# A change to a kernel

A Trainium2 kernel in raw Bass. Each change is traced through the code before it is run; then its result is given, and at the end why.

## The inputs

From the reference program:

~~~python
D_MODEL = 1024
BATCH = 1
SEQ = 256
DEPTH = 2
N_HEADS = 8
HEAD_DIM = 64
ATTN_WIDTH = 512
ROPE_DIM = 16
ROPE_THETA = 500000.0
IDX_HEADS = 8
IDX_DIM = 32
IDX_ROPE_DIM = 8
TOPK_MAX = 256
Q_BLOCK = 128
POOL_GROUPS = 4
POOL_GROUP_DIM = 128
POOL_WIDTH = 512
POOL_WINDOWS = (2, 4, 8, 16)
D_FF = 2816
N_EXPERTS = 8
TOP_K_EXPERTS = 2
D_FF_EXPERT = 3584
N_DENSE = (DEPTH + 1) // 2
N_MOE = DEPTH // 2
EPS = 1e-6
IN_SPLIT_SIZES = (ATTN_WIDTH, ATTN_WIDTH, ATTN_WIDTH, IDX_HEADS * IDX_DIM, IDX_DIM, IDX_HEADS, POOL_WIDTH, D_MODEL, D_MODEL)
IN_WIDTH = 4392
kernel_name = 'hybrid_dsa_pool_moe_block'
_drawn_inputs = setup_inputs
def setup_inputs(seed: int = 0) -> dict:
    key = jax.random.key(seed)
    ks = jax.random.split(key, 20)
    def nrm(k, shape, scale):
        return jax.random.normal(k, shape, jnp.float32) * scale
    return {
        'x': nrm(ks[0], (BATCH, SEQ, D_MODEL), 1.0),
        'mix_norm': 1.0 + nrm(ks[1], (DEPTH, D_MODEL), 0.02),
        'w_in': nrm(ks[2], (DEPTH, D_MODEL, IN_WIDTH), D_MODEL ** -0.5),
        'q_norm': 1.0 + nrm(ks[3], (DEPTH, HEAD_DIM), 0.02),
        'k_norm': 1.0 + nrm(ks[4], (DEPTH, HEAD_DIM), 0.02),
        'w_pool': nrm(ks[5], (DEPTH, POOL_GROUPS, POOL_GROUP_DIM, POOL_GROUP_DIM), POOL_GROUP_DIM ** -0.5),
        'pool_scale': 1.0 + nrm(ks[6], (DEPTH, POOL_WIDTH), 0.1),
        'w_attn_proj': nrm(ks[7], (DEPTH, ATTN_WIDTH, D_MODEL), ATTN_WIDTH ** -0.5),
        'w_pool_proj': nrm(ks[8], (DEPTH, POOL_WIDTH, D_MODEL), POOL_WIDTH ** -0.5),
        'w_out': nrm(ks[9], (DEPTH, D_MODEL, D_MODEL), D_MODEL ** -0.5),
        'ffn_norm': 1.0 + nrm(ks[10], (DEPTH, D_MODEL), 0.02),
        'dense_w1': nrm(ks[11], (N_DENSE, D_MODEL, D_FF), D_MODEL ** -0.5),
        'dense_w3': nrm(ks[12], (N_DENSE, D_MODEL, D_FF), D_MODEL ** -0.5),
        'dense_w2': nrm(ks[13], (N_DENSE, D_FF, D_MODEL), D_FF ** -0.5),
        'moe_router': nrm(ks[14], (N_MOE, D_MODEL, N_EXPERTS), D_MODEL ** -0.5),
        'moe_w1': nrm(ks[15], (N_MOE, N_EXPERTS, D_MODEL, D_FF_EXPERT), D_MODEL ** -0.5),
        'moe_w3': nrm(ks[16], (N_MOE, N_EXPERTS, D_MODEL, D_FF_EXPERT), D_MODEL ** -0.5),
        'moe_w2': nrm(ks[17], (N_MOE, N_EXPERTS, D_FF_EXPERT, D_MODEL), D_FF_EXPERT ** -0.5),
    }
def setup_inputs(seed=0):
    import zlib
    import numpy as np
    out = dict(_drawn_inputs(seed))
    spreads = {}
    factors = {'q_norm': 4.132, 'k_norm': 2.883}
    for name, (base, spread) in spreads.items():
        noise = np.random.default_rng([zlib.crc32(name.encode()), seed]).standard_normal(out[name].shape)
        drawn = base * np.exp(spread * noise) if base else spread * noise
        out[name] = __import__('jax').numpy.asarray(drawn.astype(out[name].dtype))
    for name, factor in factors.items():
        out[name] = (out[name] * factor).astype(out[name].dtype)
    return out
~~~

## The kernel

This version passes the check below. Parts that the changes do not touch are left out, as marked.

~~~python
from contextlib import ExitStack
import numpy as np
import concourse.bass as bass
from concourse import mybir
F32 = mybir.dt.float32
FR = mybir.dt.float32r
I32 = mybir.dt.int32
U32 = mybir.dt.uint32
ALU = mybir.AluOpType
ACT = mybir.ActivationFunctionType
AX = mybir.AxisListType
P = 128
D = 1024
S = 256
TT = S // P
KC = D // P
# ... lines 17 to 24 left out
E = 8
# ... lines 26 to 36 left out
NB_D = FF // 256
NB_E = FFE // 512
KC_D = FF // P
KC_E = FFE // P
ZCOL = [0, 512, 1024, 1832, 3368, 3880, 2344, 2856]
ZQ, ZK, ZV, ZU, ZGP, ZGA = 0, 1, 2, 3, 4, 6
NZ = 1 + len(ZCOL)
MIX_CHUNKS = 2 + 2 * len(ZCOL) + 4 + 4
DENSE0 = MIX_CHUNKS
LAYER1 = DENSE0 + 2 * NB_D + KC_D
MOE0 = LAYER1 + MIX_CHUNKS
# ... lines 48 to 53 left out
def chunk_words(c):
    m = c - (LAYER1 if c >= LAYER1 else 0)
    if m < 2:
        return (KC // 2) * IDXW
    if DENSE0 + 2 * NB_D <= c < LAYER1:
        return HALF
    return FULL
def build(nc, A, out):
    with ExitStack() as ctx:
        def sb(name, shape, dt=F32, where=ctx):
            return where.enter_context(nc.sbuf_tensor(name, shape, dt))
        def sem(name):
            return ctx.enter_context(nc.semaphore(name))
        cst = sb("shape_constants", [P, C_END])
        pcol = sb("param_columns", [P, 40])
# ... lines 69 to 78 left out
        X = sb("x_residual", [P, TT, D])
        hThi = sb("hT_hi", [P, KC, S], FR)
# ... lines 81 to 129 left out
        hehi, helo = hThi[:, :, 0:P], hTlo[:, :, 0:P]
# ... lines 131 to 145 left out
        egate = sb("gate_in_earlier_job", [P, 2, TT], F32, moe)
        rowg = sb("row_to_gather", [P, 2 * TT], U32, moe)
        pick = sb("overflow_pick", [P, NJ - E, E], F32, moe)
        past = sb("past_first_job", [P, TT, E], F32, moe)
        rowe = sb("row_by_expert", [P, TT, E], F32, moe)
        rowc = sb("row_picked", [P, 2, TT, E], F32, moe)
        rowf = sb("row_of_choice_f", [P, 2 * TT], F32, moe)
        rowu = sb("row_of_choice", [P, 2 * TT], U32, moe)
# ... lines 154 to 161 left out
        m0 = sb("mask_first", [P, TT, E], F32, moe)
        m1 = sb("mask_second", [P, TT, E], F32, moe)
# ... lines 164 to 175 left out
        sb("late_hidden", [P, D], F32, late)
        xn = sb("x_scaled_rows", [P, TT, D], F32, late)
        yg = [[y0[:, t, :] for t in range(TT)], [xg[:], ysb[:]]]
        late.close()
        xslot = nc.dram_tensor("x_by_slot", (NJ * P, D), F32).ap()
        yslot = nc.dram_tensor("y_by_slot", (NJ * P, D), F32).ap()
        bank = [ctx.enter_context(nc.psum_tensor(f"bank{i}", [P, 512], F32)) for i in range(8)]
        s_x = [sem(f"x_half_loaded{i}") for i in range(2)]
        s_cst = sem("identity_loaded")
        s_cst2 = sem("constants_loaded")
        s_par = sem("params_loaded")
        s_gn = sem("gains_loaded")
        s_wrl = sem("router_loaded")
        s_pool = [sem(f"pool_weights_loaded{i}") for i in range(2)]
        s_ld = [sem(f"chunk_loaded{i}") for i in range(2 * SLOTS)]
        s_hi = sem("chunk_hi")
        s_lo = sem("chunk_lo")
        s_use = sem("chunk_used")
        s_prt = sem("paramsT_done")
        s_pcol = sem("param_columns_ready")
        s_sq = sem("sumsq_done")
        s_ms = sem("meansq_done")
        s_rms = sem("rms_done")
        s_rs = sem("rstd_ready")
        s_lgs = sem("logits_in_sbuf")
        s_gp = sem("pool_branch_gated")
        s_tr = sem("transposed")
        s_thi = sem("hT_hi_done")
        s_tlo = sem("hT_lo_done")
        s_za = sem("z_evac_act")
        s_idx = sem("index_ready")
        s_idxT = sem("indexT_done")
        s_idxs = sem("indexT_in_sbuf")
        s_dot = sem("index_dots_done")
        s_rel = sem("relu_done")
        s_sc = sem("scores_done")
        s_qms = sem("qk_meansq")
        s_qrm = sem("qk_rms")
        s_qk = sem("qk_roped")
        s_qkT = sem("qkT_done")
        s_qks = sem("qkT_in_sbuf")
        s_lg = sem("qk_products")
        s_mx = sem("row_max_ready")
        s_ex = sem("exp_done")
        s_pt = sem("probsT_done")
        s_pta = sem("probsT_evac_act")
        s_ptd = sem("probsT_evac_dve")
        s_pv = sem("pv_done")
        s_ao = sem("attn_out_ready")
        s_aT = sem("aT_done")
        s_ahi = sem("aT_hi_done")
        s_alo = sem("aT_lo_done")
        s_df = sem("pool_diff_done")
        s_dfs = sem("pool_diff_in_sbuf")
        s_pp = sem("pool_mixed_done")
        s_phi = sem("pT_hi_done")
# ... lines 232 to 244 left out
        s_lt = sem("router_logitsT_in_sbuf")
        s_r0 = sem("first_slot_rstd_done")
        s_rsj = sem("first_slot_rstd_in_sbuf")
        s_rl = sem("router_logits_done")
        s_gd = sem("gate_diff")
        s_ge = sem("gate_exp")
        s_mk = sem("expert_mask_ready")
        s_pos = sem("positions_done")
        s_tab = sem("job_table_ready")
        s_sel = sem("select_ready")
        s_g = sem("gather_done")
        s_ghi = sem("gather_hi")
        s_glo = sem("gather_lo")
        s_xz = sem("slots_filled")
        s_xn = sem("x_scaled")
        s_row = sem("rows_ready")
        s_xsc = sem("x_rows_in_slots")
        s_xg = sem("x_slots_loaded")
        s_ys = sem("y_slots_stored")
        s_yg = [sem(f"y_rows_gathered_{j}") for j in range(2 * TT)]
        m_si = sem("moe_silu_done")
        m_hm = sem("moe_hidden_done")
        m_ft = sem("moe_hiddenT_done")
        m_fhi = sem("moe_hiddenT_hi")
        m_flo = sem("moe_hiddenT_lo")
        m_y = sem("moe_y_in_sbuf")
        s_go = sem("earlier_y_rows_stored")
        s_idr = sem("identity_ready")
        s_rg = sem("rows_to_gather_ready")
        s_st = sem("last_selectT_done")
        s_sts = sem("last_selectT_in_sbuf")
        s_yl = sem("last_y_half_done")
        s_yhi = sem("last_y_in_sbuf")
        s_sca = sem("last_y_scattered")
        m_xa = sem("moe_x_added")
        s_dve = sem("dve_step")
        s_act = sem("act_step")
        s_out = sem("out_stored")
        block = ctx.enter_context(nc.Block())
        @block.sync
        def _(sp):
            def load(c, parts, dyn=0):
                if not (isinstance(dyn, int) and c < SLOTS):
                    sp.wait_ge(s_lo, dyn * SLOTS + (c - SLOTS + 1))
                for dst, src in parts:
                    sp.dma_start(dst, src).then_inc(s_ld[c % SLOTS], 16)
            def k_halves(c, w, rows, col, width):
                t = raw[:, c % SLOTS, 0:4 * width].rearrange("p (k n) -> p k n", n=width)
                v = w[rows:rows + 512, col:col + width].rearrange("(k p) n -> p k n", p=P)
                return [(t[:, 0:2], v[:, 0:2]), (t[:, 2:4], v[:, 2:4])]
            def up_pair(c, w1, w3, half, col):
                t = raw[:, c % SLOTS, :].rearrange("p (k n) -> p k n", n=512)
                rows = slice(half * 512, half * 512 + 512)
                return [(t[:, :, 256 * j:256 * j + 256],
                         w[rows, col].rearrange("(k p) n -> p k n", p=P)) for j, w in enumerate((w1, w3))]
            def down_row(c, w2, row):
                t = raw[:, c % SLOTS, 0:HALF]
                return [(t[:, 512 * j:512 * j + 512], w2[row, 512 * j:512 * j + 512]) for j in range(2)]
            def mixer_loads(l, c):
# ... lines 304 to 309 left out
                def fill_one(c):
                    if FILL0 <= c < FILL0 + len(fill):
# ... lines 312 to 314 left out
                        sp.dma_start(fill[c - FILL0], X[:, c % 2, :]).then_inc(s_xz, 16)
                fill = [xslot[P * j:P * j + P, :] for j in range(NJ)] + [yslot[P * j:P * j + P, :] for j in range(E - 1, NJ)]
                for q, col in enumerate(ZCOL):
# ... lines 318 to 335 left out
            for nh in range(2):
                sp.dma_start(X[:, :, 512 * nh:512 * nh + 512], A["x"][0, :, 512 * nh:512 * nh + 512].rearrange(
                    "(t p) d -> p t d", p=P)).then_inc(s_x[nh], 16)
            for l in range(2):
                base = l * LAYER1
# ... lines 341 to 402 left out
            sp.nop().then_inc(s_go, 1)
            for nh in range(2):
                for t in range(TT):
                    sp.wait_ge(m_xa, 2 * TT + TT * nh + t + 1)
                    sp.dma_start(out[0, t * P:t * P + P, 512 * nh:512 * nh + 512], X[:, t, 512 * nh:512 * nh + 512]
# ... lines 408 to 410 left out
        def _(pool):
            for l in range(2):
                if l:
                    pool.wait_ge(s_xd, 4)
                else:
                    pool.wait_ge(s_x[1], 16)
                    pool.dma_start(wr[:], A["moe_router"][0].rearrange("(k p) e -> p k e", p=P)).then_inc(s_wrl, 16)
                    pool.wait_ge(s_idx, 1)
                pool.dma_start(band[:], A["pool_band"]).then_inc(s_pool[0], 16)
                pool.dma_start(wpool[:], A["w_pool"][l].rearrange("g c d -> c g d")).then_inc(s_pool[1], 16)
            pool.wait_ge(s_rs, 4)
            for t in range(TT):
                pool.tensor_scalar(xn[:, t, :], X[:, t, :], st3[:, 3, t:t + 1], None, ALU.mult).then_inc(s_xn, 1)
            pool.wait_ge(s_xz, (2 * NJ - E + 1) * 16)
            pool.wait_ge(s_row, 1)
            for c in range(2):
                for t in range(TT):
                    if c == 0:
                        pool.wait_ge(s_xn, t + 1)
                    pool.indirect_dma_start(xslot, bass.IndirectOffsetOnAxis(rowu[:, c * TT + t:c * TT + t + 1], 0),
                                            xn[:, t, :], None).then_inc(s_xsc, 16)
            pool.wait_ge(s_rg, 1)
            pool.wait_ge(s_go, 1)
            for c in range(2):
                for t in range(TT):
                    pool.indirect_dma_start(yg[c][t], None, yslot,
                                            bass.IndirectOffsetOnAxis(rowg[:, c * TT + t:c * TT + t + 1], 0)
                                            ).then_inc(s_yg[c * TT + t], 16)
        @block.scalar
        def _(act):
            steps = [0]
            def chain(ins):
                steps[0] += 1
                ins.then_inc(s_act, 1)
                act.wait_ge(s_act, steps[0])
            def split(c, n, dyn=0):
                act.wait_ge(s_ld[c % SLOTS], dyn * 32 + 32 * (c // SLOTS + 1))
                if not (isinstance(dyn, int) and c < SLOTS):
                    act.wait_ge(s_use, dyn * SLOTS + (c - SLOTS + 1))
                act.activation(whi[:, c % SLOTS, 0:n], raw[:, c % SLOTS, 0:n], ACT.Copy).then_inc(s_hi, 1)
            def split_m(m, n, dyn):
                act.wait_ge(s_ld[m % 8], dyn * 32 + 32 * (m // 8 + 1 + (MOE0 // SLOTS if m % 8 < 4 else 0)))
                act.wait_ge(s_use, dyn * 8 + (MOE0 + m - SLOTS + 1))
                act.activation(whi[:, m % SLOTS, 0:n], raw8[m % 8][:, 0:n], ACT.Copy).then_inc(s_hi, 1)
            def ahead(c):
                split(c + LOOK, chunk_words(c + LOOK) if c + LOOK < MOE0 else FULL)
            def hT_hi(te, scale0, js=range(4)):
                for j in js:
                    act.wait_ge(s_tr, 4 * te + j + 1)
                    if scale0 is None:
                        act.activation(hThi[:, 2 * j:2 * j + 2, :], bank[j][:].rearrange("p (k t) -> p k t", t=S),
                                       ACT.Copy).then_inc(s_thi, 1)
                        continue
                    for q in range(2):
                        k = 2 * j + q
                        ins = act.activation(hThi[:, k, :], bank[j][:, q * S:q * S + S], ACT.Copy,
                                             scale=pcol[:, scale0 + k:scale0 + k + 1])
                    ins.then_inc(s_thi, 1)
            def norm(k):
                if k:
                    act.wait_ge(s_xd, 2 * k)
                for t in range(TT):
                    act.activation(xs[:, t, :], X[:, t, :], ACT.Square, accum_out=st[:, 0, t:t + 1]).then_inc(s_sq, 1)
                act.wait_ge(s_ms, k + 1)
                act.activation(st[:, 2, :], st[:, 1, :], ACT.Sqrt).then_inc(s_rms, 1)
            def squares(nh, acc):
                for t in range(TT):
                    act.activation(xs[:, t, 512 * nh:512 * nh + 512], X[:, t, 512 * nh:512 * nh + 512], ACT.Square,
                                   accum_out=acc[:, t:t + 1]).then_inc(s_sq, 1)
            def layer(l, c0):
# ... lines 481 to 556 left out
                for j in range(2):
                    act.wait_ge(s_pp, 2 * l + j + 1)
                    for q in range(2):
                        g = 2 * j + q
                        ins = act.activation(pThi[:, g, :], bank[2 + j][:, q * S:q * S + S], ACT.Copy,
                                             scale=pcol[:, 32 + 4 * l + g:33 + 4 * l + g])
# ... lines 563 to 579 left out
                ahead(c + 18)
                ahead(c + 19)
                ahead(c + 20)
                hT_hi(3 * l + 1, None, (0, 1))
                ahead(c + 21)
                hT_hi(3 * l + 1, None, (2, 3))
                ahead(c + 22)
                ahead(c + 23)
                ahead(c + 24)
                hT_hi(3 * l + 2, 16 + 8 * l, (0, 1))
                if l == 0:
                    ahead(c + 25)
                else:
                    act.activation(sq0[:, 0:1], cst[:, C_ONE:C_ONE + 1], ACT.Sqrt)
                    act.wait_ge(s_xd, 5)
                    squares(0, st[:, 0, :])
                hT_hi(3 * l + 2, 16 + 8 * l, (2, 3))
                if l == 0:
                    norm(1)
            for name, r, n in (("mix_norm", 0, 16), ("ffn_norm", 16, 16), ("pool_scale", 32, 8)):
                act.dma_start(prow[r:r + n, :], A[name].rearrange("l (k p) -> (l k) p", p=P)).then_inc(s_par, 16)
            for j, name in enumerate(("q_norm", "k_norm")):
                v = nrow[:].rearrange("o (l j d) -> o l j d", l=2, j=2)
                for l in range(2):
                    act.dma_start(v[:, l, j], A[name][l:l + 1, :]).then_inc(s_gn, 16)
            act.wait_ge(s_cst, 16)
            act.activation(sq0[:, 0:1], ident[:, 0:1], ACT.Copy)
            act.wait_ge(s_pcol, 1)
            hT_hi(0, 0, (0, 1))
            split(0, chunk_words(0))
            hT_hi(0, 0, (2, 3))
            for c in range(1, LOOK):
                split(c, chunk_words(c))
            norm(0)
            act.wait_ge(s_wrl, 16)
            act.activation(wrhi[:], wr[:], ACT.Copy).then_inc(s_wrh, 1)
            layer(0, 0)
            def silu_d(b, q):
                act.wait_ge(s_use, b * 2 + (DENSE0 + 2))
                for t in range(TT):
                    ins = act.activation(hsD[:, q, t, :], bank[4 + 2 * q + t][:, 0:256], ACT.Silu,
                                         scale=st[:, 3, t:t + 1])
                ins.then_inc(s_si, 1)
            def hid_hi_d(b, q):
                act.wait_ge(s_ft, b + 1)
                act.activation(hidDhi[:, bass.ds(b * 2, 2), :] if not isinstance(b, int) else hidDhi[:, 2 * b:2 * b + 2, :],
                               bank[q][:].rearrange("p (k t) -> p k t", t=S), ACT.Copy).then_inc(s_fhi, 1)
            ahead(DENSE0)
            act.wait_ge(s_rs, 2)
            silu_d(0, 0)
            ahead(DENSE0 + 1)
            with act.Fori(0, 4) as it:
                for u in range(2):
                    c = DENSE0 + 2 + 2 * u
                    split(c + LOOK, FULL, it)
                    hid_hi_d(it * 2 + u, u)
                    silu_d(it * 2 + (1 + u), 1 - u)
                    split(c + 1 + LOOK, FULL, it)
            for b in range(9, NB_D):
                ahead(DENSE0 + 2 * b)
                hid_hi_d(b - 1, (b - 1) % 2)
                silu_d(b, b % 2)
                ahead(DENSE0 + 2 * b + 1)
            hid_hi_d(NB_D - 1, (NB_D - 1) % 2)
            c = DENSE0 + 2 * NB_D
            with act.Fori(0, 4) as it:
                for k in range(SLOTS):
                    split(c + k + LOOK, HALF, it)
            ahead(c + 16)
            ahead(c + 17)
            ahead(c + 18)
            hT_hi(3, 8, (0, 1))
            ahead(c + 19)
            hT_hi(3, 8, (2, 3))
            ahead(c + 20)
            norm(2)
            ahead(c + 21)
            layer(1, LAYER1)
            act.wait_ge(s_xd, 6)
            for t in range(TT):
                act.activation(xrhi[:, t, :], X[:, t, :], ACT.Copy).then_inc(s_xr, 1)
            squares(1, ssq)
            act.wait_ge(s_ms, 4)
            act.activation(st3[:, 2, 0:TT], st3[:, 1, 0:TT], ACT.Sqrt).then_inc(s_rms, 1)
            ahead(LAYER1 + MIX_CHUNKS - 1)
            def gathered_hi(i):
                for j in range(2):
                    act.wait_ge(s_g, i * 2 + (j + 1))
                    for q in range(4):
                        k = 4 * j + q
                        ins = act.activation(hehi[:, k, :], bank[2 + j][:, q * P:q * P + P], ACT.Copy,
                                             scale=pcol[:, 24 + k:25 + k])
                    ins.then_inc(s_ghi, 1)
            gathered_hi(0)
            act.nop().then_inc(m_y, LEAD)
            act.nop().then_inc(s_ys, 16)
            act.activation(silu0[:, 1:2], cst[:, C_ONE:C_ONE + 1], ACT.Exp)
            act.wait_ge(s_gd, 1)
            act.activation(pr[:, 1, :], pr[:, 0, :], ACT.Exp).then_inc(s_ge, 1)
            act.wait_ge(s_tab, 1)
            final = act.value_load(tabi[0:1, 14:15], min_val=E - 1, max_val=NJ - 2)
            act.activation(silu0[:, 0:1], cst[:, C_ONE:C_ONE + 1], ACT.Silu)
            act.activation(identR[:], ident, ACT.Copy).then_inc(s_idr, 1)
            act.wait_ge(s_rsj, 1)
            def job(i, last=False):
                j8 = i * (JOB_CHUNKS // 8)
                def silu_m(b, first):
                    act.wait_ge(s_use, i * JOB_CHUNKS + b * 4 + (MOE0 + 2))
                    if not first:
                        act.wait_ge(m_ft, i * NB_E + b)
                    act.activation(hsM[:], bank[4][:], ACT.Silu, scale=rs[:, 0:1]).then_inc(m_si, 1)
                def hid_hi_m(b, q):
                    act.wait_ge(m_ft, i * NB_E + b + 1)
                    dst = hidMhi[:, 4 * b:4 * b + 4, :] if isinstance(b, int) else hidMhi[:, bass.ds(b * 4, 4), :]
                    act.activation(dst, bank[q][:].rearrange("p (k t) -> p k t", t=P), ACT.Copy).then_inc(m_fhi, 1)
                def up_block(p, n, more=0, dyn=0, first=False):
                    m = 4 * p + LOOK
                    b = more + p
                    split_m(m, n, j8 + dyn)
                    if first:
                        silu_m(b, first)
                    split_m(m + 1, n, j8 + dyn)
# ... lines 702 to 744 left out
        def _(pe):
# ... lines 746 to 752 left out
            def chunk(c, dst, ahi, alo, k0, width, start, stop, dyn=0, tiles=TT, n=4, between=None, rows=None):
                pe.wait_ge(s_hi, dyn * SLOTS + c + 1)
                bhi, blo = weights(c, n, width)
                for t in range(tiles):
                    if t == 1 and between is not None:
                        between()
                    for part, (a, b) in enumerate(((ahi, bhi), (alo, bhi), (ahi, blo))):
# ... lines 760 to 768 left out
            def transposes_hT(src, js=range(4)):
                for j in js:
# ... lines 771 to 773 left out
                    ins.then_inc(s_tr, 1)
            def x_T(k, n):
                if k:
                    pe.wait_ge(s_xd, 2 * k - 1 + n)
                transposes_hT(lambda kc, t: X[:, t, kc * P:kc * P + P], (2 * n, 2 * n + 1))
            def layer(l, c0, first=None):
                def z_block(n, half, between=None):
# ... lines 781 to 783 left out
                    rows = (s_thi, s_tlo, 12 * l + 2 + 2 * half) if n == 0 else None
                    chunk(c0 + 2 * n + half, [bank[4 + 2 * (n % 2) + t][:, 0:w] for t in range(TT)], hThi, hTlo,
# ... lines 786 to 916 left out
                chunk(c + 4, [bank[4 + t][:] for t in range(TT)], hThi, hTlo, 0, 512, True, False, between=lambda: m_T(1),
                      rows=(s_thi, s_tlo, 12 * l + 6))
                chunk(c + 5, [bank[6 + t][:] for t in range(TT)], hThi, hTlo, 0, 512, True, False)
                chunk(c + 6, [bank[4 + t][:] for t in range(TT)], hThi, hTlo, 4, 512, False, True,
                      rows=(s_thi, s_tlo, 12 * l + 8))
                chunk(c + 7, [bank[6 + t][:] for t in range(TT)], hThi, hTlo, 4, 512, False, True,
# ... lines 923 to 927 left out
            x_src = lambda kc, t: X[:, t, kc * P:kc * P + P]
# ... lines 929 to 942 left out
            def block_d(b, q, c, dyn, prev=True, prev2=True, between=None):
                dst = [bank[4 + 2 * q + t][:] for t in range(TT)]
                chunk(c, dst, hThi, hTlo, 0, 512, True, False, dyn, between=between,
                      rows=None if prev else (s_thi, s_tlo, 10))
# ... lines 947 to 950 left out
                chunk(c + 1, dst, hThi, hTlo, 4, 512, False, True, dyn, rows=None if prev else (s_thi, s_tlo, 12))
# ... lines 952 to 985 left out
            layer(1, LAYER1, first=lambda: x_T(2, 1))
# ... lines 987 to 989 left out
            for j in range(4):
                pe.wait_ge(s_tlo, 20 + j + 1)
                for k in (2 * j, 2 * j + 1):
                    ins = three(bank[4][0:E, 0:S], wrhi[:, k, :], wrlo[:, k, :], hThi[:, k, :], hTlo[:, k, :],
# ... lines 994 to 1037 left out
            def job(i, last=False):
# ... lines 1039 to 1069 left out
                for k in range(KC_E):
# ... lines 1071 to 1079 left out
                    for part, (h, w) in enumerate(((hidMhi, whi), (hidMlo, whi), (hidMhi, wlo))):
# ... lines 1081 to 1099 left out
        def _(dve):
            steps = [0]
            def chain(ins):
                steps[0] += 1
                ins.then_inc(s_dve, 1)
                dve.wait_ge(s_dve, steps[0])
# ... lines 1106 to 1113 left out
            def ahead(c):
                split(c + LOOK, chunk_words(c + LOOK) if c + LOOK < MOE0 else FULL)
            def hT_lo(te, scale0, js=range(4)):
                for j in js:
                    dve.wait_ge(s_thi, 4 * te + j + 1)
                    if scale0 is None:
                        dve.tensor_tensor(hTlo[:, 2 * j:2 * j + 2, :], bank[j][:].rearrange("p (k t) -> p k t", t=S),
                                          hThi[:, 2 * j:2 * j + 2, :], ALU.subtract).then_inc(s_tlo, 1)
                        continue
                    for q in range(2):
                        k = 2 * j + q
                        ins = dve.scalar_tensor_tensor(hTlo[:, k, :], bank[j][:, q * S:q * S + S],
                                                       pcol[:, scale0 + k:scale0 + k + 1], hThi[:, k, :],
                                                       ALU.mult, ALU.subtract)
                    ins.then_inc(s_tlo, 1)
            def rsqrt(r, rms, ms, t):
# ... lines 1130 to 1132 left out
                chain(dve.tensor_scalar(t, t, -0.5, 1.5, ALU.mult, ALU.add))
                chain(dve.tensor_tensor(r, r, t, ALU.mult))
            def norm(k):
                dve.wait_ge(s_sq, TT * (k + 1))
                chain(dve.tensor_scalar(st[:, 1, :], st[:, 0, :], 1.0 / D, EPS, ALU.mult, ALU.add))
                dve.nop().then_inc(s_ms, 1)
                dve.wait_ge(s_rms, k + 1)
                rsqrt(st[:, 3, :], st[:, 2, :], st[:, 1, :], st[:, 0, :])
                dve.nop().then_inc(s_rs, 1)
            def rope(v, half, cos, sin, tmp):
# ... lines 1143 to 1148 left out
                return dve.tensor_tensor(x2, tmp[2], tmp[3], ALU.add)
# ... lines 1150 to 1152 left out
            def layer(l, c0):
# ... lines 1154 to 1159 left out
                def scores(t):
# ... lines 1161 to 1163 left out
                    for i in range(HEADS):
# ... lines 1165 to 1167 left out
                        else:
                            chain(dve.scalar_tensor_tensor(w, L[:, i, 0:nk], wis[:, t, h:h + 1], w, ALU.mult, ALU.add))
                    d = work[:, 2 * t * P:2 * t * P + P]
                    chain(dve.tensor_tensor(d, d, cst[:, C_NEG:C_NEG + P], ALU.add))
                    dve.nop().then_inc(s_sc, 1)
# ... lines 1173 to 1187 left out
                def mask_logits(t):
# ... lines 1189 to 1192 left out
                    chain(dve.tensor_tensor(src, src, ma, ALU.add))
                def row_max(t):
                    chain(dve.tensor_reduce(sx[:, t, 0, :], L[:] if t else L0, AX.X, ALU.max))
# ... lines 1196 to 1202 left out
                def merge(nh):
# ... lines 1204 to 1208 left out
                    dve.tensor_tensor(ga, ga, gp, ALU.add).then_inc(s_m, 1)
                def add_out(nh):
                    dve.wait_ge(s_use, c0 + MIX_CHUNKS - 1 + nh)
                    if l == 0 and nh == 0:
                        dve.wait_ge(s_xz, (2 * NJ - E + 1) * 16)
                    for t in range(TT):
                        v = X[:, t, 512 * nh:512 * nh + 512]
                        ins = dve.tensor_tensor(v, v, bank[4 + 2 * nh + t][:], ALU.add)
# ... lines 1217 to 1235 left out
                chain(dve.tensor_reduce(hs32[:, 2, :], flat.rearrange("p (g d) -> p g d", d=HD), AX.X, ALU.add))
                chain(dve.tensor_scalar(hs32[:, 0, :], hs32[:, 2, :], 1.0 / HD, EPS, ALU.mult, ALU.add))
                dve.nop().then_inc(s_qms, 1)
# ... lines 1239 to 1256 left out
                for t in range(TT):
                    d = madd[:, 2 * t * P:2 * t * P + P]
                    ins = dve.tensor_tensor(d, d, cst[:, C_NEG:C_NEG + P], ALU.add)
# ... lines 1260 to 1265 left out
                for j in range(2):
                    dve.wait_ge(s_phi, 2 * l + j + 1)
                    for q in range(2):
                        g = 2 * j + q
                        ins = dve.scalar_tensor_tensor(pTlo[:, g, :], bank[2 + j][:, q * S:q * S + S],
                                                       pcol[:, 32 + 4 * l + g:33 + 4 * l + g], pThi[:, g, :],
# ... lines 1272 to 1291 left out
                for j in range(2):
                    dve.wait_ge(s_ahi, 2 * l + j + 1)
                    dve.tensor_tensor(aTlo[:, 2 * j:2 * j + 2, :], bank[2 + j][:].rearrange("p (k t) -> p k t", t=S),
                                      aThi[:, 2 * j:2 * j + 2, :], ALU.subtract).then_inc(s_alo, 1)
                gate_pool(1)
                ahead(c + 18)
                merge(0)
                ahead(c + 19)
                hT_lo(3 * l + 1, None, (0, 1))
                merge(1)
                ahead(c + 20)
                hT_lo(3 * l + 1, None, (2, 3))
                ahead(c + 21)
                ahead(c + 22)
                ahead(c + 23)
                add_out(0)
                ahead(c + 24)
                hT_lo(3 * l + 2, 16 + 8 * l, (0, 1))
                add_out(1)
                if l == 0:
                    ahead(c + 25)
                hT_lo(3 * l + 2, 16 + 8 * l, (2, 3))
                if l == 0:
                    norm(1)
            for s in (s_flo, m_flo):
                dve.nop().then_inc(s, LEAD)
            dve.wait_ge(s_prt, 1)
            dve.tensor_copy(pcol[:], bank[6][:, 0:40]).then_inc(s_pcol, 1)
            dve.wait_ge(s_pcol, 1)
            hT_lo(0, 0, (0, 1))
            split(0, chunk_words(0))
            hT_lo(0, 0, (2, 3))
            split(1, chunk_words(1))
            for c in range(2, LOOK):
                split(c, chunk_words(c))
            norm(0)
            dve.wait_ge(s_wrh, 1)
            dve.tensor_tensor(wrlo[:], wr[:], wrhi[:], ALU.subtract).then_inc(s_wrh, 1)
            layer(0, 0)
            def mul_d(b, q):
                dve.wait_ge(s_si, b + 1)
                for t in range(TT):
                    ins = dve.scalar_tensor_tensor(hsD[:, q, t, :], bank[4 + 2 * q + t][:, 256:512],
                                                   st[:, 3, t:t + 1], hsD[:, q, t, :], ALU.mult, ALU.mult)
                ins.then_inc(s_hm, 1)
            def hid_lo_d(b, q):
                dve.wait_ge(s_fhi, b + 1)
                hi, lo = (x[:, 2 * b:2 * b + 2, :] if isinstance(b, int) else x[:, bass.ds(b * 2, 2), :]
                          for x in (hidDhi, hidDlo))
                dve.tensor_tensor(lo, bank[q][:].rearrange("p (k t) -> p k t", t=S), hi, ALU.subtract).then_inc(s_flo, 1)
            ahead(DENSE0)
            mul_d(0, 0)
            ahead(DENSE0 + 1)
            with dve.Fori(0, 4) as it:
                for u in range(2):
                    c = DENSE0 + 2 + 2 * u
                    split(c + LOOK, FULL, it)
                    hid_lo_d(it * 2 + u, u)
# ... lines 1350 to 1361 left out
            def add_down(nh):
                for t in range(TT):
                    v = X[:, t, 512 * nh:512 * nh + 512]
                    ins = dve.tensor_tensor(v, v, bank[4 + 2 * t + nh][:], ALU.add)
# ... lines 1366 to 1372 left out
            dve.wait_ge(s_use, LAYER1)
# ... lines 1374 to 1379 left out
            layer(1, LAYER1)
# ... lines 1381 to 1392 left out
            for t in range(TT):
                dve.tensor_scalar(m0[:, t, :], iota8, ixf[:, t, 0:1], None, ALU.is_equal)
                ins = dve.tensor_scalar(m1[:, t, :], iota8, ixf[:, t, 1:2], None, ALU.is_equal)
            chain(ins)
            chain(dve.tensor_tensor(tmp8[:], m0[:], m1[:], ALU.add))
            dve.nop().then_inc(s_mk, 1)
            def rows_lo(t):
                dve.wait_ge(s_xr, t + 1)
                dve.tensor_tensor(xrlo[:, t, :], X[:, t, :], xrhi[:, t, :], ALU.subtract).then_inc(s_xrl, 1)
# ... lines 1402 to 1404 left out
            chain(dve.scalar_tensor_tensor(pm[:], pos, 1.0, tmp8[:], ALU.add, ALU.mult))
            chain(dve.tensor_scalar(pm[:], pm[:], -1.0, None, ALU.add))
# ... lines 1407 to 1410 left out
            dve.wait_ge(s_sq, 5 * TT)
            dve.tensor_tensor(pr[:, 0, :], v8[:, :, 1], v8[:, :, 0], ALU.subtract)
            ms2 = st3[:, 1, 0:TT]
            chain(dve.tensor_scalar(ms2, ssq[:], 1.0 / D, EPS, ALU.mult, ALU.add))
            chain(dve.scalar_tensor_tensor(ms2, st[:, 0, :], 1.0 / D, ms2, ALU.mult, ALU.add))
            dve.nop().then_inc(s_ms, 1)
            over, cum, rank, one8 = (ov[:, i, :] for i in range(4))
            nq = NJ - E
            dve.wait_ge(s_pos, 2)
            dve.tensor_scalar(over, bank[7][:, 0:E], float(P), None, ALU.is_gt)
            chain(dve.memset(one8, 1.0))
            chain(dve.tensor_tensor_scan(cum, one8, over, 0.0, ALU.mult, ALU.add))
            chain(dve.tensor_tensor(rank, cum, over, ALU.mult))
            dve.tensor_copy(tabf[:, 0:E], iota8)
            dve.memset(tabf[:, NJ:14], 0.0)
            dve.tensor_scalar(tabf[:, 14:15], cum[:, E - 1:E], float(E - 1), None, ALU.add)
            dve.tensor_scalar(tabf[:, 15:16], cum[:, E - 1:E], float(E), None, ALU.add)
            number = cst[:, C_IOTA + 1:C_IOTA + 1 + nq].rearrange("p (q o) -> p q o", o=1).broadcast_to([P, nq, E])
            chain(dve.tensor_tensor(pick[:], ov[:, 2:3, :].broadcast_to([P, nq, E]), number, ALU.is_equal))
            iotas = cst[:, C_IOTA:C_IOTA + E].rearrange("p (o e) -> p o e", o=1)
            dve.tensor_tensor(picke[:], pick[:], iotas.broadcast_to([P, nq, E]), ALU.mult)
            dve.tensor_scalar(past[:], pm[:], float(P), None, ALU.is_ge)
            dve.scalar_tensor_tensor(rowe[:], iotas.broadcast_to([P, TT, E]), float(P), pm[:], ALU.mult, ALU.add)
            chain(dve.scalar_tensor_tensor(one8, iota8, -1.0, rank, ALU.mult, ALU.add))
            dve.tensor_reduce(tabf[:, E:NJ], picke[:], AX.X, ALU.add)
            chain(dve.tensor_scalar(one8, one8, float(E - 2), float(P), ALU.add, ALU.mult))
            chain(dve.tensor_tensor(past[:], past[:], ov[:, 3:4, :].broadcast_to([P, TT, E]), ALU.mult))
            dve.tensor_copy(tabi[:], tabf[:]).then_inc(s_tab, 1)
            chain(dve.tensor_tensor(rowe[:], rowe[:], past[:], ALU.add))
            for c, m in enumerate((m0, m1)):
                ins = dve.tensor_tensor(rowc[:, c], m[:], rowe[:], ALU.mult)
            chain(ins)
            chain(dve.tensor_reduce(rowf[:], rowc[:].rearrange("p c t e -> p (c t) e"), AX.X, ALU.add))
            dve.tensor_copy(rowu[:], rowf[:]).then_inc(s_row, 1)
            def gates():
                dve.wait_ge(s_ge, 1)
                chain(dve.tensor_scalar(pr[:, 2, :], pr[:, 1, :], 1.0, None, ALU.add))
                chain(dve.reciprocal(pr[:, 2, :], pr[:, 2, :]))
                chain(dve.tensor_tensor(pr[:, 3, :], pr[:, 1, :], pr[:, 2, :], ALU.mult))
            def gathered_lo(i):
                for j in range(2):
                    dve.wait_ge(s_ghi, i * 2 + (j + 1))
                    for q in range(4):
                        k = 4 * j + q
                        ins = dve.scalar_tensor_tensor(helo[:, k, :], bank[2 + j][:, q * P:q * P + P],
                                                       pcol[:, 24 + k:25 + k], hehi[:, k, :], ALU.mult, ALU.subtract)
                    ins.then_inc(s_glo, 1)
            gathered_lo(0)
            dve.wait_ge(s_r0, 1)
            chain(dve.tensor_scalar(st3[:, 1:3, TT:TT + 1], bank[6][:, 16:18].rearrange("p (a o) -> p a o", o=1), EPS, None, ALU.max))
            rsqrt(st3[:, 3, :], st3[:, 2, :], st3[:, 1, :], st3[:, 0, :])
            dve.nop().then_inc(s_rs, 1)
            dve.tensor_copy(rs[:], st3[:, 3, TT:TT + 1]).then_inc(s_rsj, 1)
            dve.tensor_tensor(pr[:, 0, :], pr[:, 0, :], st3[:, 3, 0:TT], ALU.mult).then_inc(s_gd, 1)
            split(LAYER1 + MIX_CHUNKS - 1 + LOOK, FULL)
            gates()
            dve.wait_ge(s_tab, 1)
            final = dve.value_load(tabi[0:1, 14:15], min_val=E - 1, max_val=NJ - 2)
            def last_rows():
                row = rowf[:].rearrange("p (c t) -> p c t", t=TT)
                chain(dve.tensor_scalar(lbase[:], tabf[:, 14:15], float(P), None, ALU.mult))
                chain(dve.tensor_scalar(lrel[:], row, lbase[:], None, ALU.subtract))
                dve.tensor_tensor(lpos[:], lrel[:, 0, :], lrel[:, 1, :], ALU.max)
                chain(dve.tensor_scalar(lin[:], lrel[:], 0.0, None, ALU.is_ge))
                for t in range(TT):
                    ins = dve.tensor_scalar(selR[:, t, :], cst[:, C_IOTA:C_IOTA + P], lpos[:, t:t + 1], None, ALU.is_equal)
                ins.then_inc(s_sel, 1)
            def last_gates():
                row = rowf[:].rearrange("p (c t) -> p c t", t=TT)
                for c in range(2):
                    ins = dve.tensor_tensor(lrow[:, c, :], row[:, 1 - c, :], row[:, c, :], ALU.subtract)
                dve.tensor_tensor(egate[:], pr[:, 2:4, :], lin[:], ALU.mult)
                chain(ins)
                chain(dve.tensor_tensor(lrow[:], lrow[:], lin[:], ALU.mult))
                chain(dve.tensor_tensor(lrow[:], lrow[:], row, ALU.add))
                dve.tensor_copy(rowg[:], lrow[:].rearrange("p c t -> p (c t)")).then_inc(s_rg, 1)
                chain(dve.tensor_tensor(lgate[:], egate[:, 0, :], egate[:, 1, :], ALU.add))
                chain(dve.tensor_tensor(egate[:], pr[:, 2:4, :], egate[:], ALU.subtract))
            def job(i, last=False):
                j8 = i * (JOB_CHUNKS // 8)
                def mul_m(b):
                    dve.wait_ge(m_si, i * NB_E + b + 1)
                    dve.wait_ge(s_use, i * JOB_CHUNKS + b * 4 + (MOE0 + 4))
                    dve.scalar_tensor_tensor(hsM[:], bank[5][:], rs[:, 0:1], hsM[:], ALU.mult, ALU.mult).then_inc(m_hm, 1)
                def hid_lo_m(b, q):
                    dve.wait_ge(m_fhi, i * NB_E + b + 1)
                    dve.tensor_tensor(hidMlo[:, 4 * b:4 * b + 4, :], bank[q][:].rearrange("p (k t) -> p k t", t=P),
                                      hidMhi[:, 4 * b:4 * b + 4, :], ALU.subtract).then_inc(m_flo, 1)
                def up_block(b, n):
                    m = 4 * b + LOOK
                    split_m(m, n, j8)
                    split_m(m + 1, n, j8)
                    if b:
                        hid_lo_m(b - 1, (b - 1) % 2)
                    split_m(m + 2, n, j8)
                    mul_m(b)
                    split_m(m + 3, n, j8)
                for b in range(NB_E - 1):
                    up_block(b, FULL)
                    if last and b == 2:
                        last_rows()
                    if last and b == 3:
                        last_gates()
                up_block(NB_E - 1, HALF)
                d0 = 4 * NB_E + LOOK
                for k in range(4):
                    split_m(d0 + k, HALF, j8)
                if not last:
                    gathered_lo(i + 1)
                hid_lo_m(NB_E - 1, (NB_E - 1) % 2)
                with dve.Fori(0, 2) as it:
                    for k in range(4, 12):
                        split_m(d0 + k, HALF, j8 + it)
                for k in range(20, 24):
                    split_m(d0 + k, HALF, j8)
                if not last:
                    dve.memset(rs[:], 1.0)
                    for k in range(24, 28):
                        split_m(d0 + k, FULL, j8)
            with dve.Fori(0, final) as i:
                job(i)
            job(final, last=True)
            for c in range(2):
                for t in range(TT):
                    dve.wait_ge(s_yg[c * TT + t], 16)
                    if c:
                        dve.wait_ge(m_xa, t + 1)
                    dve.scalar_tensor_tensor(X[:, t, :], yg[c][t], egate[:, c, t:t + 1], X[:, t, :],
                                             ALU.mult, ALU.add).then_inc(m_xa, 1)
            for nh in range(2):
                for t in range(TT):
                    dve.wait_ge(s_sca, 2 * nh + t + 1)
                    dve.wait_ge(m_xa, TT + t + 1)
                    v = X[:, t, 512 * nh:512 * nh + 512]
                    dve.scalar_tensor_tensor(v, bank[2 + 2 * nh + t][:], lgate[:, t:t + 1], v,
                                             ALU.mult, ALU.add).then_inc(m_xa, 1)
def shape_constants():
    c = np.zeros((P, C_END), np.float32)
    i = np.arange(P)
    c[:, C_ID:C_ID + P] = np.eye(P)
    c[:, C_TRI:C_TRI + P] = i[:, None] < i[None, :]
    c[:, C_NEG:C_NEG + P] = np.where(i[None, :] <= i[:, None], 0.0, NEG)
    c[:, C_IOTA:C_IOTA + P] = i[None, :]
    c[:, C_ONE:C_ONE + P] = 1.0
    pos = np.arange(S, dtype=np.float32)
    for rot, co, so in ((ROT, C_COS, C_SIN), (IROT, C_COSI, C_SINI)):
        inv = np.power(np.float32(THETA), -np.arange(0, rot, 2, dtype=np.float32) / np.float32(rot))
        ang = (pos[:, None] * inv[None, :]).astype(np.float32)
        for f, o in ((np.cos, co), (np.sin, so)):
            t = f(ang.astype(np.float64)).astype(np.float32).reshape(TT, P, rot // 2)
            c[:, o:o + TT * rot // 2] = t.transpose(1, 0, 2).reshape(P, -1)
    band = np.zeros((GROUPS, S, S))
    for g, w in enumerate(WINDOWS):
        for t in range(S):
            band[g, max(0, t - w + 1):t + 1, t] = 1.0 / min(t + 1, w)
            band[g, t, t] -= 1.0
# ... lines 1567 to 1582 left out
~~~

## The check

Each version is built for the chip and then run in the instruction-level simulator with its race detector on. The run must end, and the outputs must be finite and agree with the reference within bounds. A version can fail by a data race, a semaphore race, a deadlock, NaN or inf, wrong values, a read of memory that it has not written, or a refusal by the build. The simulator fills memory that was never written with NaN and refuses most reads of bytes that still belong to an earlier tile.

## Change 1, to the kernel above

~~~diff
--- before.py
+++ after.py
@@ -271,6 +271,8 @@
         s_go = sem("earlier_y_rows_stored")
         s_idr = sem("identity_ready")
         s_rg = sem("rows_to_gather_ready")
+        s_eg = sem("gates_of_earlier_jobs_ready")
+        s_py = sem("earlier_y_scaled")
         s_st = sem("last_selectT_done")
         s_sts = sem("last_selectT_in_sbuf")
         s_yl = sem("last_y_half_done")
@@ -436,6 +438,12 @@
                     pool.indirect_dma_start(yg[c][t], None, yslot,
                                             bass.IndirectOffsetOnAxis(rowg[:, c * TT + t:c * TT + t + 1], 0)
                                             ).then_inc(s_yg[c * TT + t], 16)
+            pool.wait_ge(s_eg, 1)
+            for t in range(TT):
+                pool.wait_ge(s_yg[t], 16)
+                pool.tensor_scalar(yg[0][t], yg[0][t], egate[:, 0, t:t + 1], None, ALU.mult).then_inc(s_py, 1)
+                pool.wait_ge(s_py, t + 1)
+                pool.tensor_tensor(X[:, t, :], X[:, t, :], yg[0][t], ALU.add).then_inc(m_xa, 1)
         @block.scalar
         def _(act):
             steps = [0]
@@ -1486,6 +1494,7 @@
                 dve.tensor_copy(rowg[:], lrow[:].rearrange("p c t -> p (c t)")).then_inc(s_rg, 1)
                 chain(dve.tensor_tensor(lgate[:], egate[:, 0, :], egate[:, 1, :], ALU.add))
                 chain(dve.tensor_tensor(egate[:], pr[:, 2:4, :], egate[:], ALU.subtract))
+                dve.nop().then_inc(s_eg, 1)
             def job(i, last=False):
                 j8 = i * (JOB_CHUNKS // 8)
                 def mul_m(b):
@@ -1530,11 +1539,10 @@
             with dve.Fori(0, final) as i:
                 job(i)
             job(final, last=True)
-            for c in range(2):
+            for c in (1,):
                 for t in range(TT):
                     dve.wait_ge(s_yg[c * TT + t], 16)
-                    if c:
-                        dve.wait_ge(m_xa, t + 1)
+                    dve.wait_ge(m_xa, t + 1)
                     dve.scalar_tensor_tensor(X[:, t, :], yg[c][t], egate[:, c, t:t + 1], X[:, t, :],
                                              ALU.mult, ALU.add).then_inc(m_xa, 1)
             for nh in range(2):
~~~

### Trace

1. The diff by hunk.
   - Two semaphores are added, `s_eg` and `s_py`.
   - The Pool queue, after its four gathers, gains a wait on `s_eg`. For t in 0, 1 it then gains an in-place scale of `yg[0][t]` by `egate[:, 0, t]` (increments `s_py`) and an add into `X[:, t, :]` (increments `m_xa`).
   - `last_gates` gains `dve.nop().then_inc(s_eg, 1)`.
   - The DVE tail loses its c = 0 trips. Its c = 1 trips keep `s_yg[c * TT + t]` and now always wait for `m_xa >= t + 1`.
   - No PSUM bank is touched and no shape changes.

2. Legality of the Pool instructions. `pool.tensor_scalar(yg[0][t], yg[0][t], egate[:, 0, t:t + 1], None, ALU.mult)` has the form of the existing `xn` instruction: fp32 in SBUF with a [P, 1] scalar. `tensor_tensor` takes `X[:, t, :]` and `y0[:, t, :]`, both SBUF F32 of width 1024. GpSimd cannot touch PSUM, and none is used. Both forms are in order.

3. Who writes `egate` before Pool reads it? `last_gates` writes the product `pr * lin`, then `chain(dve.tensor_tensor(egate[:], pr[:, 2:4, :], egate[:], ALU.subtract))`. `chain` makes the DVE wait for completion through `s_dve`. The nop that raises `s_eg` comes after that wait, so although a nop alone is no completion signal, here the write has landed. Pool's `wait_ge(s_eg, 1)` therefore sees final gates. `last_gates` runs once, in the last job at b == 3, so the count reaches 1.

4. Could `s_eg` close a cycle? Pool waits for it only after issuing the gathers. Those need `s_rg`, raised a few lines earlier in `last_gates`, and `s_go` from the sync queue. The DVE tail waits on Pool only after `job(final, last=True)`, which already includes the nop. No printed line makes the job need `m_xa`. No cycle appears.

5. Scale, then add, on Pool. The gather for t lands at `s_yg[t] >= 16`, and each of those semaphores has one DMA. The scale raises `s_py` to t + 1, and Pool waits for t + 1 before the add reads `yg[0][t]`. At t = 0 the value is 1, at t = 1 it is 2, and Pool is the only incrementer. The read-after-write is closed.

6. Earlier users of X. Did DVE's `add_out(1)` in layer 1 finish before Pool writes X? `last_gates` follows it by many chained steps. ACT's squares of X feed `dve.wait_ge(s_sq, 5 * TT)`, its copies of X feed `s_xr` in `rows_lo`, and both lie on the DVE before `s_eg`. Pool's own `xn` reads are closed by its `s_xn` waits. The sync fills that read X are closed by `s_xz`. The first Pool add is clear of older traffic.

7. Counts on `m_xa`. Before the change all eight increments came from the DVE in order: 4 in the gather loop and 4 in the last loop. Now Pool gives 2, the c = 1 trips give 2, and the last loop gives 4, still 8. The sync queue waits for `2 * TT + TT * nh + t + 1`, that is 5 to 8, all reached. The total says nothing yet about whose increments meet each intermediate wait.

8. First DVE trip, c = 1, t = 0. It waits for `m_xa >= 1`. Only Pool's add at t = 0 can have raised it first, since the DVE has raised nothing and Pool's adds go in order behind the waits on `s_py`. `X[:, 0, :]` has its first contribution. The DVE then runs its `scalar_tensor_tensor` on `X[:, 0, :]` and raises `m_xa` by 1.

9. Second DVE trip, c = 1, t = 1. It waits for `m_xa >= 2`. Which increments can make 2? One schedule is Pool t = 0 and Pool t = 1, the intended pair. Another is Pool t = 0 plus the DVE's own t = 0. In the second, Pool's add into `X[:, 1, :]` need not have begun. Does another line order it? `s_yg[3] >= 16` reports only the fourth gather. Nothing on the DVE waits on `s_py`, and no Pool semaphore besides `m_xa` covers the add. Nothing closes it.

10. Is the second schedule likely? After `m_xa` reaches 1, Pool still has a 1024-element scale and then a two-input add, while the DVE has a single 1024-element instruction. The Trainium skill, in its GPSIMD reference, puts a two-input elementwise instruction on Pool at about 2.6 cycles per element against about 1 on the DVE. The DVE's 1024 elements take roughly 1.2 µs, and Pool's add alone takes over 2 µs after its scale. With both c = 1 rows already gathered, the DVE reaches 2 first and passes. It then reads and writes `X[:, 1, :]` while Pool reads and writes the same bytes. One contribution can be lost.

11. The last loop. At t = 0 the wait for 3 can be met by Pool 0, DVE 0 and DVE 1, which suffices for `X[:, 0, :]`. At nh = 0, t = 1 the wait for 4 can be met by Pool 0, DVE 0, DVE 1 and the DVE's own first last-loop increment, again without Pool 1. The mixture recurs there. The sync queue's wait for 5 has the same weakness in counting, since the eight increments come from two unordered engines.

12. Weighing. Values, gates, operands and deadlock checks close. The fault is that `m_xa` is incremented by Pool and by the DVE with no order between Pool's second increment and the DVE's first, while the DVE waits for 2. That ambiguity exists on every schedule and is met at the wait itself, ahead of the conflicting accesses to `X[:, 1, :]` that follow from it. The forecast is a semaphore race, with the data race on X as its consequence and the nearest alternative report.

Verdict before the run: it fails with a semaphore race (chance of passing: 4 in 100).

### Result

The version failed with a data race.

~~~text
RaceCondition: Single-core race (core 0)
READ(x_residual) without proper synchronization with prior op WRITE(x_residual) which is DVE instruction #1129, but this READ is only synchronized with DVE instructions through #1119.
Prior Instruction I-7961 : DVE TensorScalarPtr wait:S[moe_x_added]>=2 out=[dt.float32@x_residual_set+1024:[[2048, 128], [1, 1024]]] in=[dt.float32@y_slot_rows_set:[[1024, 128], [1, 1024]], dt.float32@gate_in_earlier_job_set+3:[[4, 128], [1, 1]], dt.float32@x_residual_set+1024:[[2048, 128], [1, 1024]]] op0=AluOpType.mult reverse0=False op1=AluOpType.add reverse1=False apply_transpose=False is_tensor_scalar_addr=False is_scalar_tensor_tensor=True is_tensor_tensor_scan=False negate_second_output=False  update:S[moe_x_added]++1
Current Instruction I-1283 :  PL TensorTensor wait:S[earlier_y_scaled]>=2 out=[dt.float32@x_residual_set+1024:[[2048, 128], [1, 1024]]] in=[dt.float32@x_residual_set+1024:[[2048, 128], [1, 1024]], dt.float32@y_first_choice_set+1024:[[2048, 128], [1, 1024]]] op=AluOpType.add  update:S[moe_x_added]++1
~~~

## Trying a fix

Step 9 found it. I-7961, DVE #1129, is the c = 1, t = 1 trip, whose `moe_x_added` wait for 2 passed on Pool 0 plus DVE 0; I-1283 is Pool's t = 1 add. Pool's adds need their own semaphore, with the step 11 waits recounted.

~~~diff
--- before.py
+++ after.py
@@ -274,4 +274,5 @@
         s_eg = sem("gates_of_earlier_jobs_ready")
         s_py = sem("earlier_y_scaled")
+        s_pa = sem("earlier_y_added")
         s_st = sem("last_selectT_done")
         s_sts = sem("last_selectT_in_sbuf")
@@ -406,5 +407,5 @@
             for nh in range(2):
                 for t in range(TT):
-                    sp.wait_ge(m_xa, 2 * TT + TT * nh + t + 1)
+                    sp.wait_ge(m_xa, TT + TT * nh + t + 1)
                     sp.dma_start(out[0, t * P:t * P + P, 512 * nh:512 * nh + 512], X[:, t, 512 * nh:512 * nh + 512]
                                  ).then_inc(s_out, 16)
@@ -444,5 +445,5 @@
                 pool.tensor_scalar(yg[0][t], yg[0][t], egate[:, 0, t:t + 1], None, ALU.mult).then_inc(s_py, 1)
                 pool.wait_ge(s_py, t + 1)
-                pool.tensor_tensor(X[:, t, :], X[:, t, :], yg[0][t], ALU.add).then_inc(m_xa, 1)
+                pool.tensor_tensor(X[:, t, :], X[:, t, :], yg[0][t], ALU.add).then_inc(s_pa, 1)
         @block.scalar
         def _(act):
@@ -1543,5 +1544,5 @@
                 for t in range(TT):
                     dve.wait_ge(s_yg[c * TT + t], 16)
-                    dve.wait_ge(m_xa, t + 1)
+                    dve.wait_ge(s_pa, t + 1)
                     dve.scalar_tensor_tensor(X[:, t, :], yg[c][t], egate[:, c, t:t + 1], X[:, t, :],
                                              ALU.mult, ALU.add).then_inc(m_xa, 1)
@@ -1549,5 +1550,5 @@
                 for t in range(TT):
                     dve.wait_ge(s_sca, 2 * nh + t + 1)
-                    dve.wait_ge(m_xa, TT + t + 1)
+                    dve.wait_ge(m_xa, t + 1)
                     v = X[:, t, 512 * nh:512 * nh + 512]
                     dve.scalar_tensor_tensor(v, bank[2 + 2 * nh + t][:], lgate[:, t:t + 1], v,
~~~

Each `s_pa` count now names one Pool add, so the DVE cannot pass on its own increment. `m_xa` has only DVE increments, six in all: 1 and 2 close the c = 1 rows, and 3 to 6 release the four stores. The risks are a wait on `m_xa` in a left-out line that still expects eight and one more semaphore. Neither looks likely, and Pool's t = 0 add already ran without a report. Chance of passing: 93 in 100.

The patched version passed the check.

The pass bears out that each count now names one instruction: `s_pa` is raised by Pool alone and `m_xa` by the DVE alone, six times. The patch cures the fault and gives up nothing of the change: Pool keeps its scale and add, and `s_pa` orders each only before the DVE instruction on the same row. That no left-out line waits for the old total was a guess, and the pass supports it; the patched version was not run on a chip.

## Why change 1 failed

The rule that decides the case is the message's: two accesses by different engines to the same bytes, one of them a write, need a chain of waits between them. A total raised by two unordered engines gives such a chain only where the count cannot be reached without the increment of the access in question; here 2 could be reached without Pool's second. Before the change all eight increments of `m_xa` came from the DVE in order, so each count stood for one known instruction.

A chip is exposed too: the Trainium skill's architecture page calls unsynchronised concurrent access to the same memory a real hazard. Its SBUF page makes two such instructions contend for an exclusive port pair, which may happen to serialise them but does not fix which comes first.

The trace in hindsight. Steps 9 and 10 reached the cause and the order that the run showed. Step 12 chose the wrong report: "That ambiguity exists on every schedule and is met at the wait itself". The DVE's wait for 2 passed unreported. For this wait, an increment that it did not count is safe only when it is ordered after the wait or after the counted increments. The one in doubt, Pool's second, is raised when its add completes, and the report came at that add's read of X, so the data race was met first.

Step 11 is right that the sync queue's wait for 5 has the mixed count, but its store is not the one whose data is at risk. Before the DVE's first last-loop increment the count is at most 2 + 2 = 4, so at 5 `X[:, 0, 0:512]` is complete whichever increments made the count, though the wait stays ambiguous: it can be met with or without Pool 1. The store at risk is the one behind 6: Pool 0 plus five DVE increments make 6 without Pool 1, and the store of `X[:, 1, 0:512]` could miss Pool's add.

Step 10 also left out the port contention between the two engines. The patched version has neither the mixed waits nor the weak store: the DVE takes Pool's add through `s_pa` first, and its own increments alone release the stores.

To carry over. When part of a serial accumulation moves to a second engine, recount each wait on the shared counter with the waiter's own increments included. If the count can be reached without the other engine's access to the same bytes, forecast the unordered access pair as a data race as readily as a semaphore race.
